# A change to a kernel

A Trainium2 kernel in Tile. Each change is traced through the code before it is run; then its result is given, and at the end why.

## The inputs

From the reference program:

~~~python
D_MODEL = 1024
BATCH = 1
SEQ = 512
DEPTH = 2
CTX_LEN = 256
GRID_W = 64
EXPAND = 2
D_INNER = EXPAND * D_MODEL
HG_KEY_DIM = 128
HG_HEADS = D_INNER // HG_KEY_DIM
HG_VAL_DIM = D_INNER // HG_HEADS
HG_CHUNK = 64
RG_BLOCK = 256
RG_HEADS = D_INNER // RG_BLOCK
RG_CONV_W = 4
RG_C = 8.0
N_HG = (DEPTH + 1) // 2
N_RG = DEPTH // 2
EPS = 1e-6
kernel_name = 'hybrid_hgrn2_rglru_prefix_dit'
F32 = jnp.float32
_drawn_inputs = setup_inputs
def setup_inputs(seed: int = 0) -> dict:
    key = jax.random.key(seed)
    ks = jax.random.split(key, 24)
    n = jax.random.normal
    D, E = D_MODEL, D_INNER
    u = jax.random.uniform(ks[21], (N_RG, 2, E), minval=0.9, maxval=0.999)
    s = u ** (1.0 / RG_C)
    return {
        'x': n(ks[0], (BATCH, SEQ, D), F32),
        'c': n(ks[1], (BATCH, D), F32),
        'ctx': n(ks[2], (BATCH, CTX_LEN, D), F32),
        'c_ctx': n(ks[3], (D,), F32),
        'ada_w': n(ks[4], (DEPTH, D, 3 * D), F32) * (0.5 * D ** -0.5),
        'ada_b': n(ks[5], (DEPTH, 3 * D), F32) * 0.02,
        'norm_g': 1.0 + 0.02 * n(ks[6], (DEPTH, D), F32),
        'final_norm_g': 1.0 + 0.02 * n(ks[7], (D,), F32),
        'hg_w_in': n(ks[8], (N_HG, D, 5 * E), F32) * D ** -0.5,
        'hg_lower_bounds': n(ks[9], (DEPTH + 1, E), F32) * 0.5,
        'hg_norm_g': 1.0 + 0.02 * n(ks[10], (N_HG, E), F32),
        'hg_w_out': n(ks[11], (N_HG, E, D), F32) * E ** -0.5,
        'rg_w_in': n(ks[12], (N_RG, D, 2 * E), F32) * D ** -0.5,
        'rg_conv_w': n(ks[13], (N_RG, RG_CONV_W, E), F32) * RG_CONV_W ** -0.5,
        'rg_conv_b': n(ks[14], (N_RG, E), F32) * 0.02,
        'rg_w_a': n(ks[15], (N_RG, 2, RG_HEADS, RG_BLOCK, RG_BLOCK), F32) * RG_BLOCK ** -0.5,
        'rg_b_a': n(ks[16], (N_RG, 2, E), F32) * 0.02,
        'rg_w_x': n(ks[17], (N_RG, 2, RG_HEADS, RG_BLOCK, RG_BLOCK), F32) * RG_BLOCK ** -0.5,
        'rg_b_x': n(ks[18], (N_RG, 2, E), F32) * 0.02,
        'rg_lambda': jnp.log(s) - jnp.log1p(-s),
        'rg_w_out': n(ks[19], (N_RG, E, D), F32) * E ** -0.5,
    }
def setup_inputs(seed=0):
    import zlib
    import numpy as np
    out = dict(_drawn_inputs(seed))
    spreads = {}
    factors = {'norm_g': 4.749,
     'final_norm_g': 8.62,
     'hg_lower_bounds': 8.0,
     'hg_norm_g': 8.0,
     'rg_b_a': 41.837,
     'rg_b_x': 30.854,
     'rg_conv_b': 3.24}
    for name, (base, spread) in spreads.items():
        noise = np.random.default_rng([zlib.crc32(name.encode()), seed]).standard_normal(out[name].shape)
        drawn = base * np.exp(spread * noise) if base else spread * noise
        out[name] = __import__('jax').numpy.asarray(drawn.astype(out[name].dtype))
    for name, factor in factors.items():
        out[name] = (out[name] * factor).astype(out[name].dtype)
    return out
~~~

## The kernel

This version passes the check below.

~~~python
from contextlib import ExitStack
import concourse.bass as bass
import concourse.tile as tile
from concourse import mybir
F32 = mybir.dt.float32
F32R = mybir.dt.float32r
U8 = mybir.dt.uint8
AF = mybir.ActivationFunctionType
ALU = mybir.AluOpType
PSUM = bass.MemoryType.PSUM
P = 128
CTX = 256
LAT = 512
NT = CTX + LAT
HN = NT // 2
ROWS, GW = 8, 64
DK = 8
NH = 16
NC = NT // P
NLEV = 7
NM = 5
RH = 8
EPS = 1e-6
_COLS = {}
_n = 0
for _name, _w in (("c", 16), ("ada_b0", 24), ("ada_b1", 24), ("norm_g", 16), ("final_g", 8), ("hg_lb", 48),
                  ("hg_g", 16), ("conv_w", 64), ("conv_b", 16), ("b_a", 32), ("b_x", 32), ("lam", 32)):
    _COLS[_name] = (_n, _w)
    _n += _w
NPRM = _n
NCST = P + 4
def view(t, off, dims):
    a = t[:]
    if isinstance(a, Nothing):
        return a
    return bass.AP(tensor=a.tensor, offset=a.offset + off, ap=[a.ap[0]] + [list(d) for d in dims])
def perm(ap):
    return ap.rearrange("p (w r) -> p r w", r=ROWS)
def grid(ap):
    return ap.rearrange("p (r w) -> p r w", w=GW)
def phase(main, weight, filler, total):
    interleave(upto(main, weight), weight, filler, total)
def upto(main, weight):
    n = 0.0
    for w in main:
        if w is not None:
            n += w
            yield w
        elif n >= weight:
            return
class Nothing:
    def __call__(self, *a, **k):
        return self
    __getattr__ = __getitem__ = __call__
    def __iter__(self):
        return iter((self, self))
    def __enter__(self):
        return self
    def __exit__(self, *a):
        return False
class Weights:
    def __init__(self, tc, nc, raw, hi, lo, aps, plan, ahead):
        self.tc, self.nc, self.rp, self.hp, self.lp = tc, nc, raw, hi, lo
        self.aps, self.plan, self.ahead = aps, plan, ahead
        self.taken, self.presplit, self.urgent = [], True, 0
        self.nraw = self.nsplit = 0
        self.slots = {}
        self.raws, self.parts = {}, {}
    def load(self, upto):
        while self.nraw < min(upto, len(self.plan)):
            i = self.nraw
            kind, *key = self.plan[i]
            pl, tag, cols = (self.slots if kind == "ada" else {}).get(self.plan[i], (self.rp, "raw", 1024))
            t = pl.tile([P, cols], F32, name=f"raw{i}", tag=tag)[:, :1024]
            src = self.aps[kind]
            for j in key:
                src = src[j]
            self.nc.sync.dma_start(t, src)
            self.raws[i] = t
            self.nraw += 1
    def split(self, upto):
        while self.nsplit < min(upto, len(self.plan)):
            i = self.nsplit
            self.nsplit += 1
            if self.plan[i][0] == "ada":
                continue
            self.load(i + 1)
            hi, lo = [pl.tile([P, cols], F32R, name=f"{n}{i}", tag=tag)[:, :1024] for n, (pl, tag, cols) in
                      zip(("hi", "lo"), self.slots.get(self.plan[i], ((self.hp, "hi", 1024), (self.lp, "lo", 1024))))]
            r = self.raws.pop(i)
            with self.tc.high_priority(self.urgent):
                self.nc.scalar.activation(hi, r, AF.Copy)
                self.nc.vector.tensor_tensor(lo, r, hi.bitcast(F32), ALU.subtract)
            self.parts[i] = (hi, lo)
    def split_to(self, *key):
        if self.plan is not None:
            self.split(self.plan.index(key) + 1)
    def get(self, *key):
        i = len(self.taken)
        self.taken.append(key)
        if self.plan is None:
            return Nothing()
        assert self.plan[i] == key, (self.plan[i], key)
        self.load(i + 1)
        self.split(i + 1)
        self.load(i + self.ahead)
        if self.presplit and i + 1 < len(self.plan) and self.plan[i + 1][0] != "ada":
            self.split(i + 2)
        return (self.raws if key[0] == "ada" else self.parts).pop(i)
def run_all(gen):
    for _ in gen or ():
        pass
def interleave(main, weight, filler, total):
    done, n = 0.0, 0.0
    for w in main:
        n += w
        while filler is not None and done < total * min(1.0, n / weight):
            try:
                done += next(filler)
            except StopIteration:
                filler = None
    run_all(filler)
def build(tc, ins, out, plan):
    nc = tc.nc
    PE, V, A = nc.tensor, nc.vector, nc.scalar
    es = ExitStack()
    pool = lambda name, bufs=1, **k: es.enter_context(tc.tile_pool(name=name, bufs=bufs, **k))
    one = pool("one")
    dps = pool("dps", 4, space=PSUM)
    aps = pool("aps", 4, space=PSUM)
    rawp, hip, lop, blkp = pool("rawp", 3), pool("hip", 3), pool("lop", 3), pool("blkp")
    def dtile(name):
        return dps.tile([P, 512], F32, name=name, tag="d")
    def atile(name):
        return aps.tile([P, 512], F32, name=name, tag="a")
    names = {"ada": "ada", "in": "hgw", "v": "hgv", "out": "hgo", "rin": "rgi", "gate": "rgg", "rout": "rgo"}
    W = Weights(tc, nc, rawp, hip, lop, {k: ins[n] for k, n in names.items()}, plan, 9)
    wget = W.get
    prm = one.tile([P, NPRM], F32, name="prm")
    nc.scalar.dma_start(prm, ins["prm"])
    cst = one.tile([P, NCST], F32, name="cst")
    nc.scalar.dma_start(cst, ins["cst"])
    masks = one.tile([P, NM, 32], U8, name="masks")
    ident, sel, ones_d, ones_v = cst[:, 0:P], cst[:, P:P + 2], cst[:, P + 2:P + 3], cst[:, P + 3:P + 4]
    x1 = one.tile([P, DK, NT], F32, name="x1")
    for k in range(DK):
        nc.sync.dma_start(x1[:, k], ins["x"][:, k])
    ones_r = one.tile([P, P], F32R, name="ones_r")
    A.activation(ones_r, ones_v.to_broadcast([P, P]), AF.Copy)
    def prm_(name, i=0, w=None):
        o, n = _COLS[name]
        return prm[:, o + i:o + i + (n if w is None else w)]
    epst = one.tile([P, 1], F32, name="epst")
    V.memset(epst, EPS)
    h_hi = one.tile([P, DK, NT], F32R, name="h_hi")
    h_lo = one.tile([P, DK, NT], F32R, name="h_lo")
    ada = [one.tile([P, 3, DK, 2], F32, name=f"ada{l}") for l in range(2)]
    amul = one.tile([P, DK, 2], F32, name="amul")
    sc = one.tile([P, DK, 32], F32, name="sc")
    V.memset(sc, 0.0)
    csig = one.tile([P, 16], F32, name="csig")
    A.activation(csig, prm_("c"), AF.Sigmoid)
    V.tensor_tensor(sc[:, :, 0:2], prm_("c").rearrange("p (k n) -> p k n", n=2),
                    csig.rearrange("p (k n) -> p k n", n=2), ALU.mult)
    def ada_block(l, b):
        ps = atile(f"ada{l}_{b}")
        for j in range(4):
            w = wget("ada", l, b, j)
            for k in range(2):
                PE.matmul(ps[32 * j:32 * j + 32, :], lhsT=sc[:, 2 * j + k, :], rhs=w[:, 512 * k:512 * k + 512],
                          start=k == 0, stop=k == 1, tile_position=(0, 32 * j))
            if j < 3:
                yield 480.0
        blk = blkp.tile([P, 512], F32, name=f"blk{l}_{b}", tag="blk")
        A.activation(blk, ps, AF.Copy)
        yield 500.0
        pt = atile(f"adat{l}_{b}")
        for m in range(4):
            PE.matmul(pt[:, 2 * m:2 * m + 2], lhsT=blk[:, P * m:P * m + P], rhs=sel,
                      start=m == 0, stop=m == 3, skip_group_check=True)
        b_ = prm_(f"ada_b{l}").rearrange("p (s d) -> p s d", s=3)
        for m in range(2):
            s, d = (m, 2 * b) if b < 4 else (2, 4 * (b - 4) + 2 * m)
            V.tensor_tensor(ada[l][:, s, d:d + 2, :], pt[:, 4 * m:4 * m + 4].rearrange("p (d n) -> p d n", n=2),
                            b_[:, s, d:d + 2][:, :, None].to_broadcast([P, 2, 2]), ALU.add)
        if b < 4:
            d = slice(2 * b, 2 * b + 2)
            V.scalar_tensor_tensor(amul[:, d], ada[l][:, 1, d], 1.0,
                                   prm_("norm_g", 8 * l + 2 * b, 2)[:, :, None].to_broadcast([P, 2, 2]),
                                   ALU.add, ALU.mult)
        yield 1000.0
    def rstd_of(accs, ones, tag, parts, between=()):
        n = sum(parts)
        pc = atile(f"ms{tag}")
        for i, a in enumerate(accs):
            for c in range(n):
                PE.matmul(pc[:, c:c + 1], lhsT=a[c], rhs=ones, start=c == 0 and i == 0,
                          stop=c == n - 1 and i == len(accs) - 1, skip_group_check=True)
        r = one.tile([P, 8], F32, name=f"r{tag}", tag="rstd")
        A.activation(r[:, :n], pc[:, :n], AF.Sqrt, bias=epst, scale=1.0)
        V.reciprocal(r[:, :n], r[:, :n])
        run_all(between)
        outs, c0 = [], 0
        for m in parts:
            pb = atile(f"rb{tag}_{c0}")
            for i in range(m):
                PE.matmul(pb[:, P * i:P * i + P], lhsT=r[:, c0 + i:c0 + i + 1].to_broadcast([P, P]), rhs=ident,
                          start=i == 0, stop=i == m - 1, skip_group_check=True)
            outs.append(pb[:, :P * m])
            c0 += m
        return outs
    def chunks(a, c):
        return [a[:, i:i + P] for i in range(c.start, c.stop, P)]
    def sumsq(accs, groups, tile_, k, c):
        i = [k in g for g in groups].index(True)
        if k == groups[i][0]:
            A.activation(accs[i][:, c], x1[:, k, c], AF.Square)
        else:
            t = tile_(f"sq{k}_{c.start}")[:, c]
            A.activation(t, x1[:, k, c], AF.Square)
            (nc.gpsimd if i == 0 and len(groups) == 3 else V).tensor_tensor(accs[i][:, c], accs[i][:, c], t, ALU.add)
    THREE = ((0, 1, 2, 3), (4, 5, 6), (7,))
    segs = (slice(0, CTX), slice(CTX, NT))
    lat = segs[1]
    def hchunk(l, k, i, rs, scr):
        c = segs[i]
        sh = ada[l][:, 0, k, 1 - i:2 - i]
        V.scalar_tensor_tensor(scr[:, c], x1[:, k, c], amul[:, k, 1 - i:2 - i], rs, ALU.mult, ALU.mult)
        to, src = (lambda a: a), scr[:, c]
        if l == 0 and i == 1:
            to, src = grid, perm(src)
        A.activation(to(h_hi[:, k, c]), src, AF.Identity, scale=1.0, bias=sh)
        V.scalar_tensor_tensor(to(h_lo[:, k, c]), src, sh, to(h_hi[:, k, c].bitcast(F32)), ALU.add, ALU.subtract)
    def mm3(ps, pairs, first=True, last=True, skip=False):
        n = len(pairs)
        for i, (wh, wl, xh, xl) in enumerate(pairs):
            PE.matmul(ps, lhsT=wh, rhs=xh, start=first and i == 0, stop=False, skip_group_check=skip)
            PE.matmul(ps, lhsT=wh, rhs=xl, start=False, stop=False, skip_group_check=skip)
            PE.matmul(ps, lhsT=wl, rhs=xh, start=False, stop=last and i == n - 1, skip_group_check=skip)
    def hpairs(w, c, ks=range(DK)):
        return [(w[0][:, P * k:P * k + P], w[1][:, P * k:P * k + P], h_hi[:, k, c], h_lo[:, k, c]) for k in ks]
    l0 = ExitStack()
    p0 = lambda name, bufs=1: l0.enter_context(tc.tile_pool(name=name, bufs=bufs))
    qp, kdp, tp, ap_, sp, rp = p0("qp"), p0("kdp"), p0("tp"), p0("ap"), p0("sp"), p0("rp")
    qqp, kkp, gsp, ktp = p0("qqp", 2), p0("kkp", 2), p0("gsp", 2), p0("ktp", 3)
    vp, tmp = p0("vp", 3), p0("tmp", 4)
    halves = (slice(0, HN), slice(HN, NT))
    st = [{} for _ in range(NH)]
    mtmp = tmp.tile([P, HN], F32, name="mtmp", tag="tmp")[:, :32 * NM]
    nc.scalar.dma_start(mtmp, ins["msk"])
    V.tensor_copy(masks, mtmp.rearrange("p (l t) -> p l t", l=NM))
    def tmpt(name):
        return tmp.tile([P, HN], F32, name=name, tag="tmp")
    def in_evac(h, ty, half, ps):
        s = st[h]
        c = halves[half]
        sg = tmpt(f"sg{h}_{ty}_{half}")
        sigmoid = A.activation(sg, ps, AF.Sigmoid)
        if ty == 0:
            V.tensor_tensor(s["q"][:, c], ps, sg, ALU.mult)
        elif ty == 3:
            V.scalar_tensor_tensor(s["gs"][:, c], ps, prm_("hg_g", h, 1), sg, ALU.mult, ALU.mult)
        else:
            f = s["T0"][:, ty - 1, c]
            V.tensor_scalar(f, sg, oml[:, h:h + 1], lbs[:, h:h + 1], ALU.mult, ALU.add)
            V.tensor_scalar(s["KK"][:, ty - 1, c], f, -1.0, 1.0, ALU.mult, ALU.add)
        return sigmoid
    def in_tiles(h, ty):
        s = st[h]
        if ty == 0:
            s["q"] = qp.tile([P, NT], F32, name=f"q{h}", tag="q")
        elif ty == 1:
            s["T0"] = tp.tile([P, 2, NT], F32, name=f"T0_{h}", tag="T0")
            s["KK"] = kkp.tile([P, 2, NT], F32, name=f"KK{h}", tag="KK")
        elif ty == 3:
            s["gs"] = gsp.tile([P, NT], F32, name=f"gs{h}", tag="gs")
    def in_item(h, ty):
        w = wget("in", h, ty)
        in_tiles(h, ty)
        for half, c in enumerate(halves):
            ps = dtile(f"in{h}_{ty}_{half}")[:, :HN]
            mm3(ps, hpairs(w, c, range(4)), last=False)
            yield 1960.0
            mm3(ps, hpairs(w, c, range(4, 8)), first=False)
            in_evac(h, ty, half, ps)
            yield 1960.0
    def v_item(g):
        for u in range(2):
            st[2 * g + u]["V"] = vp.tile([P, NC, P], F32, name=f"V{2 * g + u}", tag="V")
        pss = [dtile(f"v{g}_{b}") for b in range(3)]
        for part in range(2):
            whi, wlo = (w.rearrange("p (k e) -> p k e", k=4) for w in wget("v", g, part))
            for c in range(NC):
                t = slice(P * c, P * c + P)
                ps = pss[c // 2][:, 256 * (c % 2):256 * (c % 2) + 256]
                for k in range(4):
                    kk = 4 * part + k
                    for i, (xh, w) in enumerate(((h_hi, whi), (h_hi, wlo), (h_lo, whi))):
                        PE.matmul(ps, lhsT=xh[:, kk, t], rhs=w[:, k],
                                  start=part == 0 and k == 0 and i == 0 and c % 2 == 0,
                                  stop=part == 1 and k == 3 and i == 2 and c % 2 == 1, skip_group_check=True)
                if part == 1 and c % 2 == 1:
                    b = c // 2
                    src = pss[b].rearrange("p (c e) -> p c e", c=2)
                    for u in range(2):
                        A.activation(st[2 * g + u]["V"][:, 2 * b:2 * b + 2], src[:, :, P * u:P * u + P], AF.Copy)
                yield 1300.0
    def out_item(heads, accs=None, done=None):
        ws = [wget("out", h) for h in heads]
        gate = ada[0][:, 2]
        parts = segs if accs else halves
        for d, i in [(d, i) for i in range(2) for d in range(DK)] if accs else [(d, i) for d in range(DK) for i in range(2)]:
            e = slice(P * d, P * d + P)
            c = parts[i]
            ps = dtile(f"o{heads[0]}_{d}_{i}")[:, :c.stop - c.start]
            mm3(ps, [(w[0][:, e], w[1][:, e], st[h]["r"][0][:, c], st[h]["r"][1][:, c]) for h, w in zip(heads, ws)])
            for j, g in enumerate(segs):
                a, b = max(c.start, g.start), min(c.stop, g.stop)
                if a < b:
                    xs = x1[:, d, a:b]
                    V.scalar_tensor_tensor(xs, ps[:, a - c.start:b - c.start], gate[:, d, 1 - j:2 - j], xs,
                                           ALU.mult, ALU.add)
            if accs:
                sumsq(accs, THREE, lambda n: ktp.tile([P, NT], F32, name=n, tag="kt"), d, c)
                if d == DK - 1:
                    done(i)
            yield 490.0 * len(heads)
    def kgather(KK, kt, B):
        n = NT // (2 * B)
        A.activation(view(kt, 0, [[2 * B, n], [B, 2], [1, B]]), view(KK, 0, [[2 * B, n], [NT + B, 2], [1, B]]), AF.Copy)
    def prep(h):
        s = st[h]
        QQ = s["QQ"] = qqp.tile([P, 2, NT], F32, name=f"QQ{h}", tag="QQ")
        kd = s["kd"] = kdp.tile([P, NT], F32, name=f"kd{h}", tag="kd")
        kt = s["kt"] = ktp.tile([P, NT], F32, name=f"kt{h}_0", tag="kt")
        V.tensor_tensor(kd, s["KK"][:, 0], s["KK"][:, 1], ALU.add)
        kgather(s["KK"], kt, 1)
        V.tensor_tensor(QQ[:, 0], s["q"], s["T0"][:, 1], ALU.mult)
        V.tensor_tensor(QQ[:, 1], s["q"], s["T0"][:, 0], ALU.mult)
    def hgrn(h):
        s = st[h]
        KK, QQ, kt = s["KK"], s["QQ"], s["kt"]
        At = ap_.tile([P, NC, P], F32, name=f"A{h}", tag="A")
        D = tmpt(f"D{h}").rearrange("p (c t) -> p c t", t=64)[:, :, :32]
        ps = atile(f"dg{h}")
        for c in range(NC):
            for g in range(4):
                t = slice(P * c + 32 * g, P * c + 32 * g + 32)
                PE.matmul(ps[32 * g:32 * g + 32, 32 * c:32 * c + 32], lhsT=s["kd"][:, t], rhs=s["q"][:, t],
                          start=c == 0, stop=c == NC - 1, skip_group_check=True, tile_position=(0, 32 * g))
        A.activation(D, ps[:, :32 * NC].rearrange("p (c t) -> p c t", c=NC), AF.Copy)
        yield 1.5
        T = s["T0"]
        for l in range(NLEV):
            B = 1 << l
            n = NT // (2 * B)
            m = NT // B
            ps = atile(f"lv{h}_{l}")
            w = 64 if B == 64 else 32
            for c in range(NC):
                for g in range(P // w):
                    o = P * c + w * g
                    if B < 32:
                        rhs = view(QQ, o, [[2 * B, 16 // B], [NT + B, 2], [1, B]])
                    elif g % 2 == 0:
                        rhs = QQ[:, 1, o + w:o + 2 * w]
                    else:
                        rhs = QQ[:, 0, o - w:o]
                    PE.matmul(ps[w * g:w * g + w, w * c:w * c + w], lhsT=kt[:, o:o + w], rhs=rhs, start=c == 0,
                              stop=c == NC - 1, skip_group_check=True, tile_position=(0, w * g))
            kv = view(KK, 0, [[2 * B, n], [NT + B, 2], [1, B]])
            V.tensor_tensor(kv, kv, view(T, 1, [[2, n], [m - 1, 2], [0, B]]), ALU.mult)
            if l < NLEV - 1:
                kt = ktp.tile([P, NT], F32, name=f"kt{h}_{l + 1}", tag="kt")
                kgather(KK, kt, 2 * B)
            T2 = tp.tile([P, 2, n], F32, name=f"T{l + 1}_{h}", tag=f"T{l + 1}")
            V.tensor_tensor(T2, view(T, 0, [[m, 2], [2, n]]), view(T, 1, [[m, 2], [2, n]]), ALU.mult)
            qv = view(QQ, 0, [[2 * B, n], [NT + B, 2], [1, B]])
            V.tensor_tensor(qv, qv, view(T, m + 1, [[2, n], [-m - 1, 2], [0, B]]), ALU.mult)
            psv = ps[:, :w * NC].rearrange("p (c t) -> p c t", c=NC)
            if B < 32:
                V.copy_predicated(D, masks[:, l][:, None, :].to_broadcast([P, NC, 32]), psv)
            else:
                for g in range(P // w):
                    q = slice(w * g, w * g + w)
                    k = slice(w * (g ^ 1), w * (g ^ 1) + w)
                    A.activation(At[q, :, k], psv[q], AF.Copy)
            if B == 16:
                for g in range(4):
                    q = slice(32 * g, 32 * g + 32)
                    A.activation(At[q, :, q], D[q], AF.Copy)
            T = T2
            yield 4.0 - 0.3 * l
        for dr, cs in ((0, (0, 1, 2)), (1, (0, 1)), (0, (3, 4)), (1, (3, 4, 5))):
            ps = atile(f"kT{h}_{dr}_{cs[0]}")
            for i, c in enumerate(cs):
                PE.matmul(ps[:, P * i:P * i + P], lhsT=KK[:, dr, P * c:P * c + P], rhs=ident, is_transpose=True,
                          start=i == 0, stop=i == len(cs) - 1, skip_group_check=True)
            A.activation(KK[:, dr, P * cs[0]:P * (cs[-1] + 1)], ps[:, :P * len(cs)], AF.Copy)
        yield 2.0
        Vt = s["V"]
        S = sp.tile([P, 2, NC - 1, P], F32, name=f"S{h}", tag="S")
        chain = {0: [0, 1, 2, 3, 4, 5], 1: [1, 0, 5, 4, 3, 2]}
        slot = {(dr, c): i for dr in chain for i, c in enumerate(chain[dr][1:])}
        for part in ((0, 3), (3, 5)):
            for dr in range(2):
                ps = atile(f"U{h}_{dr}_{part[0]}")
                for i in range(part[0], part[1]):
                    c = chain[dr][i]
                    PE.matmul(ps[:, P * (i - part[0]):P * (i - part[0]) + P], lhsT=KK[:, dr, P * c:P * c + P],
                              rhs=Vt[:, c], start=i == part[0], stop=i == part[1] - 1, skip_group_check=True)
                for i in range(part[0], part[1]):
                    u = ps[:, P * (i - part[0]):P * (i - part[0]) + P]
                    if i == 0:
                        A.activation(S[:, dr, 0], u, AF.Copy)
                    else:
                        c = chain[dr][i]
                        V.scalar_tensor_tensor(S[:, dr, i], S[:, dr, i - 1], T[:, dr, c:c + 1], u, ALU.mult, ALU.add)
            yield 1.5
        if h == NH - 2:
            r_ = kkp.tile([P, 2, NT], F32R, name=f"r{h}", tag="KK")
            rhi, rlo = r_[:, 0], r_[:, 1]
        else:
            rhi, rlo = [rp.tile([P, NT], F32R, name=f"r{n}{h}", tag=f"r{n}{h % 2}") for n in ("hi", "lo")]
        s["r"] = (rhi, rlo)
        parts = halves if h < NH - 1 else segs
        pos, sqs = [], []
        for half, c_ in enumerate(parts):
            ps = atile(f"o{h}_{half}")
            cs = range(c_.start // P, c_.stop // P)
            pos.append(ps[:, :P * len(cs)])
            for i, c in enumerate(cs):
                t = slice(P * c, P * c + P)
                po = ps[:, P * i:P * i + P]
                ops = [(Vt[:, c], At[:, c])]
                if c != 0:
                    ops.append((S[:, 0, slot[0, c]], QQ[:, 1, t]))
                if c != 1:
                    ops.append((S[:, 1, slot[1, c]], QQ[:, 0, t]))
                for j, (a, b) in enumerate(ops):
                    PE.matmul(po, lhsT=a, rhs=b, start=i == 0 and j == 0, stop=c == cs[-1] and j == len(ops) - 1,
                              skip_group_check=True)
            sq = tmpt(f"sq{h}_{half}") if h < NH - 1 else ktp.tile([P, NT], F32, name=f"sq{h}_{half}", tag="kt")
            sq = sq[:, :P * len(cs)]
            A.activation(sq, pos[half], AF.Square)
            sqs.append(sq)
            if h < NH - 1:
                if half == 0:
                    shi, slo = [ktp.tile([P, NT], F32R, name=f"s{n}{h}", tag="kt") for n in ("hi", "lo")]
                A.activation(shi[:, c_], sq, AF.Copy)
                V.tensor_tensor(slo[:, c_], sq, shi[:, c_].bitcast(F32), ALU.subtract)
            yield 1.3
        if h < NH - 1:
            for half, c in enumerate(parts):
                pm = atile(f"pm{h}_{half}")[:, :HN]
                PE.matmul(pm, lhsT=ones_r, rhs=shi[:, c], start=True, stop=False)
                PE.matmul(pm, lhsT=ones_r, rhs=slo[:, c], start=False, stop=True)
                A.activation(sqs[half], pm, AF.Sqrt, bias=epst, scale=1.0)
            yield 0.5
        for half, c in enumerate(parts):
            g = s["gs"][:, c]
            if h < NH - 1:
                rs = sqs[half]
                V.reciprocal(rs, rs)
                V.tensor_tensor(rs, rs, pos[half], ALU.mult)
                V.tensor_tensor(rs, rs, g, ALU.mult)
            else:
                rs = g
                V.tensor_tensor(g, g, pos[half], ALU.mult)
                n = c.stop - c.start
                V.tensor_tensor(g, g, rstd_of([chunks(sqs[half], slice(0, n))], ones_v, f"v{half}", (n // P,))[0],
                                ALU.mult)
            if half == 0:
                A.activation(rhi[:, :CTX], rs[:, :CTX], AF.Copy)
                V.tensor_tensor(rlo[:, :CTX], rs[:, :CTX], rhi[:, :CTX].bitcast(F32), ALU.subtract)
            r0, r1 = [max(i - CTX, 0) // GW for i in (c.start, c.stop)]
            if r1:
                src = grid(rs[:, -GW * (r1 - r0):])
                A.activation(perm(rhi[:, CTX:])[:, r0:r1], src, AF.Copy)
                V.tensor_tensor(perm(rlo[:, CTX:])[:, r0:r1], src, perm(rhi[:, CTX:].bitcast(F32))[:, r0:r1],
                                ALU.subtract)
            yield 3.5
    HW = 1.5 + 28.0 - 6.3 + 2.0 + 3.0 + 1.6 + 1.5 + 7.0
    wide = [(qqp, "QQ", 2 * NT), (kkp, "KK", 2 * NT), (sp, "S", 2 * (NC - 1) * P), (qqp, "QQ", 2 * NT),
            (kkp, "KK", 2 * NT), (tp, "T0", 2 * NT)]
    for i in range(16):
        W.slots["ada", 0, i // 4, i % 4] = (rawp, "raw", 1024) if i in (10, 11) else wide[(i if i < 10 else i - 2) % 6]
    W.slots["v", 0, 0] = (wide[2], wide[0])
    acc0 = kdp.tile([P, NT], F32, name="acc0", tag="kd")
    for k in range(DK):
        sumsq([acc0], (range(DK),), lambda n: ktp.tile([P, NT], F32, name=n, tag="kt"), k, slice(0, NT))
    lbt = one.tile([P, 6, 16], F32, name="lbt")
    lbs, oml = lbt[:, 4], lbt[:, 5]
    l3 = prm_("hg_lb").rearrange("p (r h) -> p r h", r=3)
    V.tensor_tensor(lbt[:, 3], l3[:, 0], l3[:, 1], ALU.max)
    V.tensor_tensor(lbt[:, 3], lbt[:, 3], l3[:, 2], ALU.max)
    for r in range(3):
        V.tensor_tensor(lbt[:, r], l3[:, r], lbt[:, 3], ALU.subtract)
    A.activation(lbt[:, 0:3], lbt[:, 0:3], AF.Exp)
    V.tensor_tensor(lbt[:, 3], lbt[:, 0], lbt[:, 1], ALU.add)
    V.tensor_tensor(lbt[:, 3], lbt[:, 3], lbt[:, 2], ALU.add)
    V.reciprocal(lbt[:, 3], lbt[:, 3])
    V.tensor_tensor(lbs, lbt[:, 0], lbt[:, 3], ALU.mult)
    V.tensor_scalar(oml, lbs, -1.0, 1.0, ALU.mult, ALU.add)
    W.presplit = False
    rs0 = qp.tile([P, NT], F32, name="rs0", tag="q")
    block = ada_block(0, 0)
    for _ in range(3):
        next(block)
    pbs = rstd_of([chunks(acc0, slice(0, NT))], ones_d, "h0", (2, 4), block)
    for i, pb in enumerate(pbs):
        A.activation(rs0[:, segs[i]], pb, AF.Copy)
    wi = [wget("in", 0, 0)]
    first = [(ty, half, (dtile if ty < 2 else atile)(f"in0_{ty}_{half}")[:, :HN]) for ty in range(3) for half in range(2)]
    def first_in(k):
        for ty, half, ps in first:
            mm3(ps, hpairs(wi[ty], halves[half], [k]), first=k == 0, last=k == DK - 1)
    for b in range(4):
        for k in (2 * b, 2 * b + 1):
            scr = ktp.tile([P, NT], F32, name=f"scr0_{k}", tag="kt")
            for i, c in enumerate(segs):
                hchunk(0, k, i, rs0[:, c] if k else pbs[i], scr)
            if k == 0:
                wi.append(wget("in", 0, 1))
        if b < 3:
            run_all(ada_block(0, b + 1))
        if b == 0:
            wi.append(wget("in", 0, 2))
        if b == 2:
            W.split_to("v", 0, 0)
        first_in(2 * b)
        first_in(2 * b + 1)
    W.ahead, W.presplit, W.urgent = 3, True, 200
    for ty, half, ps in first:
        if half == 0:
            in_tiles(0, ty)
        evac = in_evac(0, ty, half, ps)
    spt = one.tile([P, 7, 32], F32, name="spt")
    sp8, spm8, spm16 = spt[:, 4], spt[:, 5], spt[:, 6]
    lam = prm_("lam")
    with tc.issue_after(getattr(evac, "ins", evac)):
        A.activation(spt[:, 0], lam, AF.Abs)
    A.activation(spt[:, 0], spt[:, 0], AF.Exp, scale=-1.0)
    V.tensor_scalar(spt[:, 1], spt[:, 0], 2.0, None, ALU.add)
    V.reciprocal(spt[:, 1], spt[:, 1])
    V.tensor_tensor(spt[:, 0], spt[:, 0], spt[:, 1], ALU.mult)
    V.tensor_tensor(spt[:, 1], spt[:, 0], spt[:, 0], ALU.mult)
    V.tensor_scalar(spt[:, 2], spt[:, 1], 2.0 / 17, 2.0 / 15, ALU.mult, ALU.add)
    for n in (13, 11, 9, 7, 5, 3, 1):
        V.tensor_tensor(spt[:, 2], spt[:, 2], spt[:, 1], ALU.mult)
        V.tensor_scalar(spt[:, 2], spt[:, 2], 2.0 / n, None, ALU.add)
    V.tensor_tensor(spt[:, 2], spt[:, 2], spt[:, 0], ALU.mult)
    V.tensor_scalar(spt[:, 3], lam, -1.0, 0.0, ALU.mult, ALU.max)
    V.tensor_tensor(spt[:, 2], spt[:, 2], spt[:, 3], ALU.add)
    V.tensor_scalar(sp8, spt[:, 2], 8.0, None, ALU.mult)
    V.tensor_scalar(spm8, spt[:, 2], -8.0, None, ALU.mult)
    V.tensor_scalar(spm16, spt[:, 2], -16.0, None, ALU.mult)
    prep(0)
    def weave(gen, gens, every):
        side = chain_(gens)
        for i, x in enumerate(gen):
            yield x
            if i % every == every - 1:
                next(side, None)
        run_all(side)
    def chain_(gens):
        for g in gens:
            yield from g
    def head_in(h):
        outs = out_item((h - 3, h - 2)) if h % 2 and h >= 3 else None
        yield from in_item(h, 0)
        yield from in_item(h, 1)
        yield from in_item(h, 2)
        prep(h)
        if h % 2 == 0:
            yield from v_item(h // 2)
        if h < NH - 1:
            yield from outs or ()
            yield from in_item(h, 3)
    def extra(h):
        if h in (1, 2):
            return [ada_block(0, 3 + h)]
        return [ada_block(1, h - 10)] if h >= 10 else []
    for h in range(NH):
        if h == 0:
            fill, total = [v_item(0), in_item(0, 3), weave(head_in(1), extra(1), 3)], 54700.0
        elif h < NH - 1:
            fill, total = [weave(head_in(h + 1), extra(h + 1), 3)], 47000.0 if h < NH - 2 else 23500.0
        else:
            fill, total = [in_item(h, 3), out_item((h - 3, h - 2, h - 1))], 31400.0
        interleave(hgrn(h), HW, chain_(fill), total)
    accs1 = [pl.tile([P, n], F32, name=f"acc1_{i}", tag=t)[:, :NT]
             for i, (pl, t, n) in enumerate(((kdp, "kd", NT), (qp, "q", NT), (sp, "S", 2 * (NC - 1) * P)))]
    rs1 = []
    def norm1(i):
        c = segs[i]
        rs1.extend(rstd_of([chunks(a, c) for a in accs1], ones_d, f"h1_{i}", ((c.stop - c.start) // P,)))
    run_all(out_item((NH - 1,), accs1, norm1))
    W.presplit = False
    wx = [wget("rin", 0, 0, e) for e in range(2)]
    first = [[(w, dtile(f"rc{e}")[:, :CTX]) for e, w in enumerate(wx)]]
    wg = wget("rin", 0, 1, 0)
    first.append([(w, (dtile if e < 2 else atile)(f"rl{e}")) for e, w in enumerate(wx + [wg])])
    scr = [ktp.tile([P, NT], F32, name=f"scr1_{k}", tag="kt") for k in range(2)]
    for i, c in enumerate(segs):
        for k in range(DK):
            hchunk(1, k, i, rs1[i], scr[k % 2])
            for w, ps in first[i]:
                mm3(ps, hpairs(w, c, [k]), first=k == 0, last=k == DK - 1)
    W.presplit = True
    l0.close()
    l1 = ExitStack()
    p1 = lambda name, bufs=1: l1.enter_context(tc.tile_pool(name=name, bufs=bufs))
    xbp, xrp, ggp, yp = p1("xbp", 2), p1("xrp"), p1("ggp", 2), p1("yp", 2)
    cp, ap1 = p1("cp", 4), p1("ap1", 2)
    rt = [{} for _ in range(RH)]
    gate1 = ada[1][:, 2]
    turn = {}
    def after(*names):
        stack = ExitStack()
        for n in names:
            if n in turn:
                stack.enter_context(tc.issue_after(getattr(turn[n], "ins", turn[n])))
        return stack
    def g_evac(j, e, ps):
        s = rt[j]
        if e == 0:
            s["gs"] = ggp.tile([P, 2, LAT], F32, name=f"gg{j}", tag="gg")
        with after("sqrt"):
            turn["gsig"] = A.activation(s["gs"][:, e], ps, AF.Sigmoid)
        V.tensor_tensor(s["gs"][:, e], ps, s["gs"][:, e], ALU.mult)
    def conv(j, e, i, ps):
        s = rt[j]
        if "xb" not in s:
            s["xb"] = xbp.tile([P, 2, NT], F32, name=f"xb{j}", tag="xb")
            s["xh"] = xrp.tile([P, 2, NT], F32R, name=f"xh{j}", tag="xh")
            s["xl"] = xrp.tile([P, 2, NT], F32R, name=f"xl{j}", tag="xl")
        xb = s["xb"][:, e]
        y = xb[:, segs[i]]
        n = segs[i].stop - segs[i].start
        cw = prm_("conv_w").rearrange("p (c t) -> p c t", t=4)[:, 2 * j + e]
        urgent = ExitStack()
        urgent.enter_context(tc.high_priority(400))
        A.activation(y, ps, AF.Identity, scale=cw[:, 2:3], bias=prm_("conv_b", 2 * j + e, 1))
        for tap, sh in ((1, 1), (0, 2), (3, -1)):
            src, dst = (ps[:, :n - sh], y[:, sh:]) if sh > 0 else (ps[:, 1:], y[:, :n - 1])
            V.scalar_tensor_tensor(dst, src, cw[:, tap:tap + 1], dst, ALU.mult, ALU.add)
        if i == 1:
            A.activation(s["xh"][:, e], xb, AF.Copy)
            V.tensor_tensor(s["xl"][:, e], xb, s["xh"][:, e].bitcast(F32), ALU.subtract)
        urgent.close()
    def rin(j, es):
        for x, e in es:
            w = wget("rin", j, x, e)
            for i, c in enumerate(segs):
                if x == 1 and i == 0:
                    continue
                n = c.stop - c.start
                ps = dtile(f"r{j}_{x}_{e}_{i}")[:, :n]
                mm3(ps, hpairs(w, c, range(4)), last=False)
                yield 5.1 * n
                mm3(ps, hpairs(w, c, range(4, 8)), first=False)
                if x == 1:
                    g_evac(j, e, ps)
                else:
                    conv(j, e, i, ps)
                yield 5.1 * n
    ALL = ((1, 0), (1, 1), (0, 0), (0, 1))
    def mixer(j, groups):
        s = rt[j]
        yh = s["yh"] = yp.tile([P, 2, LAT], F32R, name=f"yh{j}", tag="yh")
        yl = s["yl"] = yp.tile([P, 2, LAT], F32R, name=f"yl{j}", tag="yl")
        comb, parts = {}, {}
        for keys in groups:
            for d, jc in keys:
                if jc not in parts:
                    parts[jc] = [w.rearrange("p (d x i e) -> p d x i e", d=2, x=2, i=2) for w in wget("gate", j, jc)]
                whi, wlo = parts[jc]
                col = 16 * d + 2 * j + jc
                R = cp.tile([P, NT], F32, name=f"R{j}_{d}_{jc}", tag="R")
                Gt = cp.tile([P, NT], F32, name=f"G{j}_{d}_{jc}", tag="G")
                T = cp.tile([P, NT], F32, name=f"T{j}_{d}_{jc}", tag="T")
                comb[d, jc] = (R, Gt, T)
                for x, (dst, b) in enumerate(((R, "b_a"), (Gt, "b_x"))):
                    for half, c in enumerate(halves):
                        ps = atile(f"gt{j}_{d}_{jc}_{x}_{half}")[:, :HN]
                        mm3(ps, [(whi[:, d, x, i], wlo[:, d, x, i], s["xh"][:, i, c], s["xl"][:, i, c]) for i in range(2)])
                        with after("sqrt"):
                            turn["sig"] = A.activation(dst[:, c], ps, AF.Sigmoid, bias=prm_(b, col, 1), scale=1.0)
                    yield 1.0
                V.tensor_tensor(Gt, Gt, s["xb"][:, jc], ALU.mult)
            yield None
            for d, jc in keys:
                R, Gt, T = comb[d, jc]
                col = 16 * d + 2 * j + jc
                with after("sig", "gsig"):
                    A.activation(T, R, AF.Tanh, scale=sp8[:, col:col + 1])
                    A2 = ap1.tile([P, NT], F32, name=f"A{j}_{d}_{jc}", tag="A2")
                    A.activation(A2, R, AF.Exp, scale=spm16[:, col:col + 1])
                    turn["exp"] = A.activation(R, R, AF.Exp, scale=spm8[:, col:col + 1])
                V.scalar_tensor_tensor(T, A2, 1.0, T, ALU.add, ALU.mult)
                yield 2.0
            for d, jc in keys:
                T = comb[d, jc][2]
                with after("exp"):
                    turn["sqrt"] = A.activation(T, T, AF.Sqrt)
            for d, jc in keys:
                R, Gt, T = comb[d, jc]
                V.tensor_tensor(Gt, Gt, T, ALU.mult)
                if d == 0:
                    V.tensor_tensor_scan(T, R, Gt, 0.0, ALU.mult, ALU.add)
                else:
                    rev = lambda t, a, b: view(t, b - 1, [[-1, b - a]])
                    V.tensor_tensor_scan(rev(T, 0, CTX), rev(R, 0, CTX), rev(Gt, 0, CTX), 0.0, ALU.mult, ALU.add)
                    V.tensor_tensor_scan(rev(T, CTX, NT), rev(R, CTX, NT), rev(Gt, CTX, NT), T[:, 0:1],
                                         ALU.mult, ALU.add)
                    y = T[:, CTX:]
                    V.tensor_tensor(y, y, comb[0, jc][2][:, CTX:], ALU.add)
                    V.tensor_tensor(y, y, s["gs"][:, jc], ALU.mult)
                    A.activation(yh[:, jc], y, AF.Copy)
                    V.tensor_tensor(yl[:, jc], y, yh[:, jc].bitcast(F32), ALU.subtract)
                yield 3.0
    def add_out(ps, d, early=400, c=lat):
        xs = x1[:, d, c]
        with tc.high_priority(early):
            V.scalar_tensor_tensor(xs, ps, gate1[:, d, 0:1], xs, ALU.mult, ALU.add)
    def rout(j, early=400):
        s = rt[j]
        ws = [wget("rout", 2 * j + e) for e in range(2)]
        for d in range(DK):
            e = slice(P * d, P * d + P)
            ps = dtile(f"ro{j}_{d}")
            mm3(ps, [(ws[u][0][:, e], ws[u][1][:, e], s["yh"][:, u], s["yl"][:, u]) for u in range(2)])
            add_out(ps, d, early)
            yield 1300.0
    for i in range(2):
        for e in range(2):
            conv(0, e, i, first[i][e][1])
    g_evac(0, 0, first[1][2][1])
    run_all(rin(0, ALL[1:2]))
    for j in range(RH):
        last = j == RH - 1
        m = mixer(j, (((0, 0), (1, 0), (0, 1), (1, 1)),))
        if j < RH - 2:
            phase(m, 8.0, rin(j + 1, ALL[:2]), 10400.0)
            phase(m, 20.0, chain_([rin(j + 1, ALL[2:])] + ([rout(j - 1)] if j else [])), 26000.0 if j else 15600.0)
        elif not last:
            phase(m, 8.0, rin(j + 1, ALL[2:]), 15600.0)
            phase(m, 20.0, rout(j - 1), 10400.0)
        else:
            phase(m, 8.0, rin(j, ALL[:2]), 10400.0)
            run_all(m)
    run_all(rout(RH - 2, 0))
    j = RH - 1
    s = rt[j]
    accs2 = [cp.tile([P, NT], F32, name=f"acc2{i}", tag="R") for i in range(3)]
    ws = [wget("rout", 2 * j + e) for e in range(2)]
    def part(d, us, c):
        e = slice(P * d, P * d + P)
        return [(ws[u][0][:, e], ws[u][1][:, e], s["yh"][:, u, c], s["yl"][:, u, c]) for u in us]
    pss = []
    for d in range(DK):
        ps = (dtile if d < 4 else atile)(f"ro{j}_{d}")
        mm3(ps, part(d, (0,), slice(0, LAT)), last=d >= 5, skip=True)
        if d < 5:
            pss.append(ps)
        else:
            add_out(ps, d, 0)
    H, rsf = LAT // 2, []
    fin = [[pl.tile([P, 2, NT], F32, name=f"fin{i}_{t}", tag=t)[:].rearrange("p u n -> p (u n)")[:, :4 * H]
            .rearrange("p (k n) -> p k n", k=4) for pl, t in o] for i, o in
           enumerate((((xbp, "xb"), (xbp, "xb")), ((xrp, "xh"), (xrp, "xl"))))]
    def stats(i):
        cx = slice(CTX + H * i, CTX + H * i + H)
        rsf.extend(rstd_of([chunks(a, cx) for a in accs2], ones_d, f"f{i}", (2,)))
    for i in range(2):
        c = slice(H * i, H * i + H)
        cx = slice(CTX + H * i, CTX + H * i + H)
        for d in range(DK):
            ps = pss[d][:, c] if d < 5 else (dtile if i else atile)(f"ro{j}_{d}_{i}")[:, :H]
            mm3(ps, part(d, (1,), c), first=d >= 5, last=d >= 5 or i == 1, skip=True)
            add_out(ps, d, 0, cx)
            sumsq(accs2, THREE, lambda n: cp.tile([P, NT], F32, name=n, tag="G"), d, cx)
            if i == 1 and d == 4:
                stats(0)
    stats(1)
    for i, rs in enumerate(rsf):
        c = slice(H * i, H * i + H)
        cx = slice(CTX + H * i, CTX + H * i + H)
        for k in range(DK):
            o = fin[i][k // 4][:, k % 4]
            V.scalar_tensor_tensor(o, x1[:, k, cx], prm_("final_g", k, 1), rs, ALU.mult, ALU.mult)
            if k % 2:
                (nc.sync if k % 4 == 1 else nc.scalar).dma_start(out[:, k - 1:k + 1, c],
                                                                 fin[i][k // 4][:, k % 4 - 1:k % 4 + 1])
    l1.close()
    es.close()
    return W.taken
def _layout(inp):
    import numpy as np
    a = {k: np.asarray(v) for k, v in inp.items()}
    f = np.float32
    chan = lambda v: v.reshape(-1, P).T
    x = a["x"][0].reshape(ROWS, GW, 1024).transpose(1, 0, 2).reshape(LAT, 1024)
    xs = np.concatenate([a["ctx"][0], x], 0)
    o = {}
    o["x"] = xs.T.reshape(DK, P, NT).transpose(1, 0, 2)
    pr = {
        "c": np.stack([chan(a["c"][0]), chan(a["c_ctx"])], -1).reshape(P, 16),
        "ada_b0": chan(a["ada_b"][0]), "ada_b1": chan(a["ada_b"][1]),
        "norm_g": chan(a["norm_g"].reshape(-1)), "final_g": chan(a["final_norm_g"]),
        "hg_lb": chan(a["hg_lower_bounds"].reshape(-1)), "hg_g": chan(a["hg_norm_g"].reshape(-1)),
        "conv_w": a["rg_conv_w"][0].reshape(4, 16, P).transpose(2, 1, 0).reshape(P, 64),
        "conv_b": chan(a["rg_conv_b"].reshape(-1)), "b_a": chan(a["rg_b_a"].reshape(-1)),
        "b_x": chan(a["rg_b_x"].reshape(-1)), "lam": chan(a["rg_lambda"].reshape(-1)),
    }
    o["prm"] = np.concatenate([pr[k] for k in _COLS], 1)
    cst = np.zeros((P, NCST), f)
    cst[:, :P] = np.eye(P)
    for j in range(4):
        for n in range(2):
            cst[32 * j + n, P + n] = 1.0
    cst[:, P + 2] = 1.0 / 1024
    cst[:, P + 3] = 1.0 / 128
    msk = np.zeros((P, 32 * NM), f)
    i = np.arange(P)
    for l in range(NM):
        msk[:, 32 * l:32 * l + 32] = ((i % 32 >> l)[:, None] ^ (i[:32] >> l)[None, :]) == 1
    o["cst"], o["msk"] = cst, msk
    w = a["ada_w"].reshape(2, DK, P, 3, 1024)
    blocks = [np.concatenate([w[:, :, :, 0, 256 * b:256 * b + 256], w[:, :, :, 1, 256 * b:256 * b + 256]], -1)
              for b in range(4)]
    blocks += [w[:, :, :, 2, 512 * b:512 * b + 512] for b in range(2)]
    w = np.stack(blocks, 1)
    o["ada"] = w.reshape(2, 6, 4, 2, P, 512).transpose(0, 1, 2, 4, 3, 5).reshape(2, 6, 4, P, 1024)
    w = a["hg_w_in"][0].reshape(DK, P, 5, NH, P)
    o["hgw"] = w[:, :, [0, 2, 3, 4]].transpose(3, 2, 1, 0, 4).reshape(NH, 4, P, 1024)
    w = w[:, :, 1].reshape(2, 4, P, NH // 2, 2 * P)
    o["hgv"] = w.transpose(3, 0, 2, 1, 4).reshape(NH // 2, 2, P, 1024)
    o["hgo"] = a["hg_w_out"][0].reshape(NH, P, 1024)
    w = a["rg_w_in"][0].reshape(DK, P, 2, RH, 2, P)
    o["rgi"] = w.transpose(3, 2, 4, 1, 0, 5).reshape(RH, 2, 2, P, 1024)
    w = np.stack([a["rg_w_a"][0], a["rg_w_x"][0]], 1).reshape(2, 2, RH, 2, P, 2, P)
    o["rgg"] = w.transpose(2, 5, 4, 0, 1, 3, 6).reshape(RH, 2, P, 1024)
    o["rgo"] = a["rg_w_out"][0].reshape(16, P, 1024)
    return {k: np.ascontiguousarray(v) for k, v in o.items()}
def kernel(**inputs):
    import numpy as _np
    import concourse.bacc as _bacc
    from concourse.bass_utils import run_bass_kernel_spmd as _run
    nc = _bacc.Bacc("TRN2", target_bir_lowering=False, num_devices=1)
    arrays, ins = {}, {}
    for name, a in _layout(inputs).items():
        arrays[f"in_{name}_dram"] = a
        ins[name] = nc.dram_tensor(f"in_{name}_dram", a.shape, mybir.dt.from_np(a.dtype), kind="ExternalInput").ap()
    out = nc.dram_tensor("out_0_dram", (P, DK, LAT), F32, kind="ExternalOutput").ap()
    plan = build(Nothing(), Nothing(), Nothing(), None)
    with tile.TileContext(nc) as tc:
        build(tc, ins, out, plan)
    r = _run(nc, [arrays], core_ids=[0])
    o = _np.asarray(r.results[0]["out_0_dram"])
    o = o.transpose(2, 1, 0).reshape(GW, ROWS, 1024).transpose(1, 0, 2)
    return _np.ascontiguousarray(o.reshape(1, LAT, 1024))
~~~

## The check

Each version is built for the chip and then run in the instruction-level simulator with its race detector on. The run must end, and the outputs must be finite and agree with the reference within bounds. A version can fail by a data race, a semaphore race, a deadlock, NaN or inf, wrong values, a read of memory that it has not written, or a refusal by the build. The simulator fills memory that was never written with NaN and refuses most reads of bytes that still belong to an earlier tile. Tile gives a tile its slot at its first write; tiles of one tag take their slots in the order in which the code first writes them, while other ready work may be reordered; a deadlock over slots is found when the kernel is built.

## Change 1, to the kernel above

~~~diff
--- before.py
+++ after.py
@@ -748,8 +748,8 @@
             phase(m, 8.0, rin(j + 1, ALL[2:]), 15600.0)
             phase(m, 20.0, rout(j - 1), 10400.0)
         else:
-            phase(m, 8.0, rin(j, ALL[:2]), 10400.0)
-            run_all(m)
+            phase(m, 4.0, None, 1.0)
+            interleave(m, 24.0, rin(j, ALL[:2]), 10400.0)
     run_all(rout(RH - 2, 0))
     j = RH - 1
     s = rt[j]
~~~

### Trace

1. One hunk, in the `else` branch for j = RH-1 = 7. `phase(m, 8.0, rin(j, ALL[:2]), 10400.0)` becomes `phase(m, 4.0, None, 1.0)`, and `run_all(m)` becomes `interleave(m, 24.0, rin(j, ALL[:2]), 10400.0)`. This moves the two gate projections `("rin", 7, 1, 0)` and `("rin", 7, 1, 1)`. It affects the trace position of their "raw", "hi" and "lo" tiles, their PSUM "d" tiles, and the writes of `gg7` (tag "gg", 2 bufs).

2. Does `phase(m, 4.0, None, 1.0)` stop halfway through the gates? `mixer` has one group of four keys. It yields 1.0 twice per key, giving 8.0, then `yield None`, then four times 2.0, then four times 3.0. `upto` returns only on a `None` with n >= 4.0, so it runs all eight gate steps and stops at the `None`, as before. With filler `None` the while loop is skipped and `run_all(None)` iterates `()`. The generator stays alive because `m` holds it. This closes.

3. Does the remaining `m` give `interleave` a `None` to add? The single `None` has been consumed. The remaining yields are 2, 2, 2, 2, 3, 3, 3, 3, a sum of 20 against a weight of 24. No type error arises.

4. Does the weight plan still match? The plan comes from a dry `build` with the same Python and the same float arithmetic, so `self.plan[i] == key` holds in the new order: gate(7,0), gate(7,1), rin(7,1,0), rin(7,1,1), rout 12. At gate(7,1), `get` presplits rin(7,1,0), making three "hi" tiles: two gate tiles and that one. All gate matmuls precede the later reuse in code order, so slots free in order.

5. Who now writes `s["gs"]`, and when? `rin` with x == 1 skips i == 0. For each e it issues the first half and yields 5.1*512 = 2611.2; it then issues the second half, calls `g_evac(j, e, ps)`, and yields 2611.2. The writes of `gs[:, 0]` and `gs[:, 1]` therefore happen in the second and fourth `next(filler)`.

6. Running the loop, with target 10400*n/24 against `done`:
 - n = 2: 866.7 > 0, first `next`, done 2611.2.
 - n = 4: 1733.3, none. n = 6: 2600 < 2611.2, none.
 - n = 8: 3466.7, second `next`; `g_evac(7, 0)` creates `gg7` and writes `gs[:, 0]`; done 5222.4.
 - Next come the four Sqrts and key (0,0). n = 11: 4766.7, none.
 - Key (1,0) is traced, then n = 14: 6066.7, third `next`, the first half of e = 1; done 7833.6.
 - Key (0,1) is traced, then n = 17: 7366.7 < 7833.6, none.
 - Key (1,1) is traced, then n = 20: 8666.7, fourth `next`, `g_evac(7, 1)`.

7. Does each reader find its data? Key (1,0) executes `V.tensor_tensor(y, y, s["gs"][:, jc], ALU.mult)` with jc = 0, between n = 11 and n = 14. `gs[:, 0]` was written at n = 8, so that read is good, and the dictionary entry exists, so no KeyError occurs.

8. Key (1,1) executes the same line with jc = 1 before the n = 20 yield. The only writes to `gs[:, 1]` are in `g_evac(7, 1)`: the Sigmoid and the following multiply. Both are traced after n = 20. The read precedes its writer in program order, so Tile orders the later write behind the read (write after read) rather than the read behind the write. No schedule can supply the value.

9. What lies in those bytes? Tag "gg" has two slots of 2*512*4 = 4096 bytes per partition. `gg5` and `gg6` were the previous tiles, and `gg7` takes the slot of `gg5`, whose column 1 was written by `g_evac(5, 1)`. The new tile has written only its first 2048 bytes, so the read covers bytes that still belong to `gg5`. The simulator refuses such a read before any value reaches the output.

10. Could the `issue_after` edges form a cycle first? `g_evac(7, 0)` follows the Sqrt of mixer 6, while the Sqrts of mixer 7 follow its own Exps. `g_evac(7, 1)` follows a Sqrt of mixer 7, and nothing earlier waits on it. All edges point backwards in trace order, so no deadlock is visible. The "d" PSUM tiles are evacuated in the order they are taken.

11. Weighing: plan, slots and edges hold. The certain fault is the key (1,1) read of `gs[:, 1]` ahead of its first write, independent of schedule. Wrong values would follow only if that read were allowed. The forecast is a refused read of another tile's bytes.

Verdict before the run: it reads memory that it has not written, or goes out of bounds (chance of passing: 3 in 100).

### Result

The version read memory that it had not written, or went out of bounds.

~~~text
RuntimeError: Attempt to read data for sbuf tensor gg7_16525 (id: 1368) accessed memory that's potentially conflicting with
  - gg5_15043 (line 628, 
~~~

## Trying a fix

Steps 8 and 9 of the trace found this: key (1,1) reads `gs[:, 1]` of `gg7_16525` (id 1368) before its write, so the bytes still belong to `gg5_15043`, whose line is 628 before the message is cut. A faster filler pace must put `g_evac(7, 1)` first.

~~~diff
--- before.py
+++ after.py
@@ -750,5 +750,5 @@
         else:
             phase(m, 4.0, None, 1.0)
-            interleave(m, 24.0, rin(j, ALL[:2]), 10400.0)
+            interleave(m, 12.0, rin(j, ALL[:2]), 10400.0)
     run_all(rout(RH - 2, 0))
     j = RH - 1
~~~

With weight 12.0 the four `next` calls fall at n = 2, 4, 8 and 11. `g_evac(7, 0)` precedes key (1,0) and `g_evac(7, 1)` precedes key (1,1), so both reads follow their writes. The order of weights is unchanged and no tile is added. The second Sigmoid now stands between the Sqrts and the key (1,1) multiply, but its edges point backwards. A fault in the tail that the refused read hid is the remaining risk, and a small one. Chance of passing: 93 in 100.

The patched version passed the check.

The run confirms that both columns of `gs` are written before they are read, and that nothing later in the kernel fails the check; the patched version was not run on a chip. The patch cures the fault. It gives up part of the spread: the projection is used up at n = 11, so keys (1,0), (0,1) and (1,1) have none of it traced among them. The order still rests on the pacing numbers alone: the weight, the total and the yielded costs.

## Why change 1 failed

The check states that the simulator refuses most reads of bytes that still belong to an earlier tile. The rest follows from how Tile derives its waits, in program order: a read traced ahead of its writer is not made to wait for it. Before the change, `phase(m, 8.0, rin(j, ALL[:2]), 10400.0)` drained the projection before `run_all(m)` reached any multiply by `gs`.

By the code, a chip would be harmed too: stale values would scale the jc = 1 half of the last block's output (not run).

The trace in hindsight. The forecast was right. Step 8 decided it, on the pacing that step 6 works out correctly, and step 9 predicted whose bytes the read would meet. The build had already tested the plan order of step 4, since `get` asserts it; the refused read left open whether the kernel runs to its end. The patched version keeps the same plan order, since `rin` is still drawn after both gate weights and before `rout`, and it passed.

To carry over. When a change moves a producer generator into a weighted interleave with its consumer, step both by hand and confirm that each tile column is written in trace order before the consumer reads it; Tile cannot make a read depend on a write traced later.
